# A change to a kernel

A Trainium2 kernel in Tile. Each change is traced through the code before it is run; then its result is given, and at the end why.

## The inputs

From the reference program:

~~~python
D_MODEL = 1024
BATCH = 1
SEQ = 256
DEPTH = 2
EPS = 1e-6
HEAD_DIM = 64
A_Q_HEADS = 8
A_KV_HEADS = 2
A_GROUP = A_Q_HEADS // A_KV_HEADS
WINDOW = 128
N_BUCKETS = 32
MAX_DISTANCE = 128
B_HEADS = 8
B_DK = 64
B_DV = 64
B_CONV = 4
CHUNK = 64
A_Q_W = A_Q_HEADS * HEAD_DIM
A_KV_W = A_KV_HEADS * HEAD_DIM
B_QK_W = B_HEADS * B_DK
B_V_W = B_HEADS * B_DV
B_QKV_W = 2 * B_QK_W + B_V_W
AB_SIZES = (A_Q_W, A_KV_W, A_KV_W, B_QKV_W, B_V_W, B_HEADS, B_HEADS)
AB_IN = sum(AB_SIZES)
AB_OUT = A_Q_W + B_V_W
LRU_WIDTH = D_MODEL
LRU_BLOCKS = 8
LRU_BW = LRU_WIDTH // LRU_BLOCKS
LRU_CONV = 4
LRU_C = 8.0
SC_WIDTH = D_MODEL // 2
SC_CONV = 3
CD_SIZES = (LRU_WIDTH, LRU_WIDTH, SC_WIDTH, SC_WIDTH, SC_WIDTH)
CD_IN = sum(CD_SIZES)
CD_OUT = LRU_WIDTH + SC_WIDTH
D_FF = 2816
N_EXPERTS = 8
TOP_K = 2
D_FF_EXPERT = 3584
N_EVEN = (DEPTH + 1) // 2
N_ODD = DEPTH // 2
kernel_name = 'hybrid_swa_deltanet_rglru_shortconv_moe'
~~~

The reference program's inputs, by name, type and shape:

~~~text
x: float32 [1, 256, 1024]
c: float32 [1, 1024]
rel_bias: float32 [32, 8]
ada_w: float32 [2, 1024, 6144]
ada_b: float32 [2, 6144]
norm_mix_w: float32 [2, 1024]
norm_ffn_w: float32 [2, 1024]
final_norm_w: float32 [1024]
ab_w_in: float32 [1, 1024, 2832]
attn_sinks: float32 [1, 8]
dn_conv_w: float32 [1, 4, 1536]
dn_a_log: float32 [1, 8]
dn_dt_bias: float32 [1, 8]
dn_norm_w: float32 [1, 64]
ab_w_out: float32 [1, 1024, 1024]
ffn_w_gate: float32 [1, 1024, 2816]
ffn_w_up: float32 [1, 1024, 2816]
ffn_w_down: float32 [1, 2816, 1024]
cd_w_in: float32 [1, 1024, 3584]
lru_conv_w: float32 [1, 4, 1024]
lru_conv_b: float32 [1, 1024]
lru_gate_a_w: float32 [1, 8, 128, 128]
lru_gate_a_b: float32 [1, 1024]
lru_gate_x_w: float32 [1, 8, 128, 128]
lru_gate_x_b: float32 [1, 1024]
lru_lambda: float32 [1, 1024]
sconv_w: float32 [1, 3, 512]
cd_w_out: float32 [1, 1536, 1024]
moe_router_w: float32 [1, 1024, 8]
moe_router_b: float32 [1, 8]
moe_w_gate: float32 [1, 8, 1024, 3584]
moe_w_up: float32 [1, 8, 1024, 3584]
moe_w_down: float32 [1, 8, 3584, 1024]
~~~

## The kernel

This version passes the check below. Parts that the changes do not touch are left out, as marked.

~~~python
import itertools
from contextlib import ExitStack
import numpy as np
import concourse.bass as bass
import concourse.tile as tile
from concourse import mybir
F32 = mybir.dt.float32
F32R = mybir.dt.float32r
BF16 = mybir.dt.bfloat16
I32 = mybir.dt.int32
AF = mybir.ActivationFunctionType
ALU = mybir.AluOpType
AX = mybir.AxisListType
PSUM = bass.MemoryType.PSUM
P = 128
T = 256
D = 1024
# ... lines 18 to 21 left out
NCH = FFE // 512
# ... lines 23 to 31 left out
COLS = dict(c=8, ada=96, nm=16, nf=16, dnc=48, lcw=32, lcb=8, gab=8, gxb=8, lam=8, scw=12)
# ... lines 33 to 37 left out
CONSTS = dict(ident=128, stri=128, slot=128, rev8=8, ones=128,
# ... lines 39 to 45 left out
def shape_constants():
# ... lines 47 to 53 left out
    put('ident', p == f)
# ... lines 55 to 74 left out
def layout(i):
    f = {k: np.asarray(v) for k, v in i.items()}
    A = {}
    A['x'] = f['x'].reshape(2, P, D).transpose(1, 0, 2)
# ... lines 79 to 81 left out
    parts = dict(ada=cols(f['ada_b']), c=cols(f['c']), nm=cols(f['norm_mix_w']), nf=cols(f['norm_ffn_w']),
# ... lines 83 to 85 left out
    A['colp'] = np.concatenate([parts[k] for k in COLS], axis=1)
    A['konst'] = shape_constants()
    A['rowp'] = np.concatenate([f['attn_sinks'].reshape(1, 8), f['dn_a_log'].reshape(1, 8),
                                f['dn_dt_bias'].reshape(1, 8), f['moe_router_b'].reshape(1, 8),
                                f['dn_norm_w'].reshape(1, 64)], axis=1)
    A['fnw'] = f['final_norm_w'].reshape(1, D)
    def blocks(w, n):
# ... lines 93 to 98 stand in the diff
    gt, bb, ab = w[:, 2304:2816], w[:, 2816:2824], w[:, 2824:2832]
    qa = qa.reshape(D, 2, 4, 64).transpose(0, 2, 1, 3).reshape(D, 512)
    gt = gt.reshape(D, 4, 2, 64).transpose(0, 2, 1, 3).reshape(D, 512)
    A['abs'] = blocks(np.concatenate([bb, ab] * 8, axis=1), 128)[0]
    A['abw'] = blocks(np.concatenate([ka, va, dk, dq, dv, qa], axis=1), 256)
    A['abg'] = blocks(gt, 256)
    wo = f['ab_w_out'][0]
    wa = wo[:512].reshape(2, 4, 64, D).transpose(1, 0, 2, 3).reshape(512, D)
    wd = wo[512:].reshape(4, 2, 64, D).transpose(1, 0, 2, 3).reshape(512, D)
    A['abo'] = np.concatenate([wa, wd], axis=0).reshape(4, 2, P, D).transpose(0, 2, 1, 3)
    dist = np.arange(P)[:, None] + P - np.arange(T)[None, :]
    idx = np.where((dist >= 0) & (dist < P), t5_bucket(dist), 32)
    tab = np.concatenate([f['rel_bias'], np.full((1, 8), -1e30, np.float32)], axis=0)
    A['bias'] = tab[idx].transpose(0, 2, 1)
    g = f['ffn_w_gate'][0].reshape(8, P, 11, 256)
    u = f['ffn_w_up'][0].reshape(8, P, 11, 256)
    A['fgu'] = np.stack([g, u], axis=0).transpose(3, 0, 2, 1, 4)
    A['fdn'] = f['ffn_w_down'][0].reshape(11, 2, P, D).transpose(0, 2, 1, 3)
    A['cdw'] = blocks(f['cd_w_in'][0], 256)
    A['cdo'] = f['cd_w_out'][0].reshape(6, 2, P, D).transpose(0, 2, 1, 3)
# ... lines 119 to 122 left out
        A[n] = f[s][0].reshape(NE, 2, 4, P, NCH, 512).transpose(0, 4, 1, 3, 2, 5)
    A['md'] = f['moe_w_down'][0].reshape(NE, NCH, 2, 2, P, D).transpose(0, 1, 2, 4, 3, 5)
    return {k: np.ascontiguousarray(v) for k, v in A.items()}
class K:
    def __init__(self, tc, A, out, dbg=None):
        self.tc, self.nc, self.A, self.out, self.dbg = tc, tc.nc, A, out, dbg or {}
# ... lines 129 to 131 left out
    def col(self, name, i, n=1):
        o = COFF[name][0] + i
        return self.colp[:, o:o + n]
    def kc(self, name):
        a, b = KOFF[name]
        return self.konst[:, a:b] if b <= NKEEP else self.konst0[:, a - NKEEP:b - NKEEP]
    def late(self):
        nc, A = self.nc, self.A
        nc.sync.dma_start(self.konst0, A['konst'][:, NKEEP:])
        nc.sync.dma_start(self.rowp, A['rowp'].to_broadcast([P, 96]))
        nc.sync.dma_start(self.konst[:, P:], A['konst'][:, P:NKEEP])
    def raw_tile(self):
        self.nraw = (self.nraw + 1) % (self.n1 + self.n3 + self.n2)
        pool = self.rawp if self.nraw < self.n1 else self.rawp3 if self.nraw < self.n1 + self.n3 else self.rawp2
# ... lines 146 to 154 stand in the diff
            self.nc.sync.dma_start(t[:, z], src.rearrange("p a b -> p (a b)")[:, z])
        return t[:, :a * b].rearrange("p (a b) -> p a b", a=a)
    def split(self, src):
        a, b = src.shape[1:]
        self.nhl = (self.nhl + 1) % (self.m1 + self.m2)
        pool = self.hlp if self.nhl < self.m1 else self.hlp2
        hi = pool.tile([P, 1024], F32R, name="hi")
        lo = pool.tile([P, 1024], F32R, name="lo")
        hv = hi[:, :a * b].rearrange("p (a b) -> p a b", a=a)
        lv = lo[:, :a * b].rearrange("p (a b) -> p a b", a=a)
        self.nc.scalar.copy(hv, src)
        n = 2 if self.fine else 1
        h = a // n if a > 1 else b // n
        for i in range(n):
            z = (slice(None), slice(i * h, i * h + h)) if a > 1 else (slice(None), slice(None), slice(i * h, i * h + h))
            self.nc.vector.tensor_tensor(lv[z], src[z], hv[z].bitcast(F32), op=ALU.subtract)
        return hv, lv
    def halves(self, src, by):
        r = self.raw(src)
        n = src.shape[1 if by == 'k' else 2] // 2
        for s in range(2):
            hs = slice(s * n, s * n + n)
            yield s, self.split(r[:, hs] if by == 'k' else r[:, :, hs])
    def mm3(self, ps, lhs, rhs, first, last):
        (lh, ll), (rh, rl) = lhs, rhs
        mm = self.nc.tensor.matmul
        mm(ps, lh, rh, start=first, stop=False)
        mm(ps, lh, rl, start=False, stop=False)
        mm(ps, ll, rh, start=False, stop=last)
    def ada_col(self, l, j, dst, plus1):
        nc = self.nc
        for u in range(4):
            raw = self.raw(self.A['adaw'][l * 24 + j * 4 + u])
            for h in range(2):
                q = 2 * u + h
                junk = self.ap.tile([P, D], BF16, name="ajunk", bufs=1)
                nc.vector.scalar_tensor_tensor(junk, raw[:, h], 1.0, self.crow, op0=ALU.mult, op1=ALU.mult,
                                               accum_out=dst[:, q:q + 1])
# ... lines 193 to 213 stand in the diff
        self.ada_col(l, j, v, plus1)
        self.row(dst, v)
    def row(self, dst, v):
        nc = self.nc
        for h in range(2):
            ps = self.psm.tile([P, 4, P], F32, name="ms")
            for q in range(4):
                nc.tensor.transpose(ps[:, q], v[:, h * 4 + q:h * 4 + q + 1].to_broadcast([P, P]), self.kc('ident'))
            nc.scalar.copy(dst[:, h * 512:h * 512 + 512], ps.rearrange("p q c -> p (q c)"))
    def table(self, f, after):
        self.nc.scalar.activation(self.dum, after, f, bias=self.one, scale=0.0)
    def rstd(self, pool, junk=None):
        nc = self.nc
        ss = pool.tile([P, 4], F32, name="ss")
        for t in range(2):
            for h in range(2):
                hs = slice(h * 512, h * 512 + 512)
                j = pool.tile([P, 512], F32, name="junk", tag="cv", bufs=2) if junk is None else junk
                nc.scalar.activation(j, self.x[:, t, hs], AF.Square, accum_out=ss[:, 2 * t + h:2 * t + h + 1])
        r = pool.tile([P, 2], F32, name="rstd")
        nc.vector.tensor_tensor(r, ss[:, 0:4:2], ss[:, 1:4:2], op=ALU.add)
# ... lines 235 to 262 stand in the diff
            nc.vector.tensor_tensor(lo[:, k], fk, hi[:, k].bitcast(F32), op=ALU.subtract)
        return hi, lo
    def proj_chan(self, units, xT, sink):
        for u, src in enumerate(units):
            ps = self.psp.tile([P, 2, T], F32, name="pj", bufs=3)
            for s, (hv, lv) in self.halves(src, 'c'):
                for k in range(8):
                    self.mm3(ps[:, s], (hv[:, k], lv[:, k]), (xT[0][:, k], xT[1][:, k]), k == 0, k == 7)
                if s == 1:
                    sink(u, ps)
                yield
    def residual(self, ps, t, h, grow, pool):
        nc = self.nc
        hs = slice(h * 512, h * 512 + 512)
        if pool is self.xtp:
            tmp = pool.tile([P, 512], F32, name="rtmp", tag=("xhi", "xlo")[h])
        else:
            tmp = pool.tile([P, 512], F32, name="rtmp", tag="Ub", bufs=2)
        nc.vector.tensor_tensor(tmp, ps, grow[:, hs], op=ALU.mult)
        nc.vector.tensor_tensor(self.x[:, t, hs], self.x[:, t, hs], tmp, op=ALU.add)
    def softplus_small(self, pool, y, shape, tag):
# ... lines 284 to 286 left out
        nc.scalar.activation(e, a, AF.Exp, scale=-1.0)
# ... lines 288 to 290 left out
        nc.vector.tensor_tensor(e, z, z, op=ALU.mult)
        nc.vector.tensor_scalar(q, e, 1.0 / 19.0, None, op0=ALU.mult)
        for m in range(17, 1, -2):
            nc.vector.scalar_tensor_tensor(q, q, 1.0 / m, e, op0=ALU.add, op1=ALU.mult)
        nc.vector.scalar_tensor_tensor(q, q, 1.0, z, op0=ALU.add, op1=ALU.mult)
# ... lines 296 to 302 stand in the diff
        M4 = [P, 2, 8, 64]
        H3 = [P, 8, 64]
        def cb():
            return self.psp.tile([P, 8, 64], F32, name="cb", bufs=4)
        def flat(ap):
            return ap.rearrange("p g c -> p (g c)")
        def conv_in(b, w0, tag, nrm):
            cv = wk.tile([P, 4, T], F32, name="cv", tag=tag, bufs=2 if tag == "cv" else 1)
            ss = []
# ... lines 312 to 324 stand in the diff
                nc.scalar.activation(cv[:, us], cv[:, us], AF.Silu)
                if nrm is not None:
                    sq = wk.tile([P, 2, T], F32, name="sq", tag="sq", bufs=2)
                    nc.scalar.activation(sq, cv[:, us], AF.Square)
                    if u == 0:
                        ss.append(cb())
                    sf = flat(ss[0])
                    for t in range(2):
                        for s in range(2):
                            o = t * 8 + (2 * u + s) * 2
                            nc.tensor.matmul(sf[:, o:o + 2], sq[:, s, t * P:(t + 1) * P], bones[:, 0:P:64],
                                             start=True, stop=True)
# ... lines 337 to 343 stand in the diff
        def small():
            hv, lv = self.split(self.raw(A['abs']))
            ps = self.psp.tile([P, 512], F32, name="pj", bufs=3)
            for k in range(8):
                self.mm3(ps[:, 0:T], (hv[:, k], lv[:, k]), (xT[0][:, k], xT[1][:, k]), k == 0, k == 7)
            abT = wk.tile([16, T], F32, name="abT", tag="Y", bufs=2)
            nc.scalar.copy(abT, ps[0:16, 0:T])
            pt = cb()
            for t in range(2):
                nc.tensor.transpose(flat(pt)[:, t * 16:t * 16 + 16], abT[:, t * P:(t + 1) * P], ident[0:16, 0:16])
            nc.vector.tensor_copy(ab.rearrange("p t h -> p (t h)"), flat(pt)[:, 0:32])
        def kv_sink(u, ps):
            nc.scalar.copy(kaT, ps[:, 0])
            vT = wk.tile([P, T], F32, name="vT", tag="pm0")
            nc.scalar.copy(vT, ps[:, 1])
            pt = cb()
            for t in range(2):
                nc.tensor.transpose(flat(pt)[:, t * P:(t + 1) * P], vT[:, t * P:(t + 1) * P], ident)
# ... lines 362 to 371 stand in the diff
        def qa_sink(u, ps):
            nc.scalar.copy(qaT[:, 2 * u:2 * u + 2], ps)
        gw = wk.tile([P, 2, 8, 64], F32, name="gw")
        def gate_proj():
            for u in range(2):
                ps = self.psp.tile([P, 2, 256], F32, name="pj", bufs=3)
                hs = slice(u * 4, u * 4 + 4)
                ws = list(self.halves(A['abg'][u], 'k'))
                for t in range(2):
                    ts_ = slice(t * P, (t + 1) * P)
                    for k in range(8):
                        hv, lv = ws[k // 4][1]
                        self.mm3(ps[:, t], (xT[0][:, k, ts_], xT[1][:, k, ts_]), (hv[:, k % 4], lv[:, k % 4]), k == 0, k == 7)
                    if t:
                        nc.scalar.activation(gw[:, :, hs], ps.rearrange("p t (h d) -> p t h d", d=64), AF.Silu)
                        nc.vector.tensor_tensor(gw[:, :, hs], gw[:, :, hs],
                                                self.rowp[:, None, None, 32:96].to_broadcast([P, 2, 4, 64]), op=ALU.mult)
                    yield
        oT = []
        def attention():
            rsum, mx8, neg, es = (wk.tile([P, 2, 8], F32, name=n) for n in ("rsum", "mx8", "neg", "es"))
            sinks = self.rowp[:, 0:8]
            bias = []
            for kv in range(2):
                for i2 in range(2):
                    bias.append(wk.tile([P, 2, T], F32, name=f"bias{kv}", tag=("sq", "cpad")[kv], bufs=2))
                    nc.scalar.dma_start(bias[-1], A['bias'][:, kv * 4 + i2 * 2:kv * 4 + i2 * 2 + 2])
            oT.append(self.xtp.tile([P, 8, T], F32R, name="ohi", tag="xhi"))
            oT.append(self.xtp.tile([P, 8, T], F32R, name="olo", tag="xlo"))
            rounds = [(kv, t) for kv in range(2) for t in range(2)]
            pms = {}
            def scores(kv, t):
# ... lines 404 to 408 left out
                for i2 in range(0, 4, 2):
                    lg = self.psp.tile([P, 2, nk], F32, name="pj", bufs=3)
                    for i in range(2):
                        nc.tensor.matmul(lg[:, i], qaT[e, i2 + i, t * P:(t + 1) * P], kaT[e, 0:nk], start=True, stop=True)
                    nc.vector.scalar_tensor_tensor(pm[:, i2:i2 + 2], lg, 0.125, bias[kv * 2 + i2 // 2][:, :, k0:],
                                                   op0=ALU.mult, op1=ALU.add)
                nc.vector.tensor_reduce(mx8[:, t, hs], pm, axis=AX.X, op=ALU.max)
                nc.vector.tensor_tensor(mx8[:, t, hs], mx8[:, t, hs], sinks[:, hs], op=ALU.max)
                nc.vector.tensor_scalar(neg[:, t, hs], mx8[:, t, hs], -1.0, None, op0=ALU.mult)
                nc.vector.tensor_tensor(es[:, t, hs], sinks[:, hs], mx8[:, t, hs], op=ALU.subtract)
                for i in range(4):
                    h = kv * 4 + i
                    nc.scalar.activation(pm[:, i], pm[:, i], AF.Exp, bias=neg[:, t, h:h + 1],
                                         accum_out=rsum[:, t, h:h + 1])
# ... lines 423 to 427 left out
                for i in range(4):
                    h = kv * 4 + i
                    nc.scalar.activation(pm[:, i], pm[:, i], AF.Copy, scale=rsum[:, t, h:h + 1])
            def values(kv, t):
                e = slice(kv * 64, kv * 64 + 64)
                pm = pms.pop((kv, t))
                pT = wk.tile([P, 2, 4, P], F32, name="pT", bufs=1)
                for s in range(t + 1):
                    pp = self.psp.tile([P, 4, P], F32, name="pj", bufs=3)
                    for i in range(4):
                        nc.tensor.transpose(pp[:, i], pm[:, i, s * P:(s + 1) * P], ident)
                    nc.scalar.copy(pT[:, s], pp)
                po = self.psp.tile([P, 4, P], F32, name="pj", bufs=3)
# ... lines 441 to 444 left out
                nc.scalar.copy(oT[0][e, 0:4, ts_], po[e])
                nc.vector.tensor_tensor(oT[1][e, 0:4, ts_], po[e], oT[0][e, 0:4, ts_].bitcast(F32), op=ALU.subtract)
            for i in range(5):
                if i < 4:
                    scores(*rounds[i])
                    yield
                if i:
                    values(*rounds[i - 1])
                    yield
        parts = dict(q=gq, v=gv, k=self.proj_chan([A['abw'][0]], xT, kv_sink),
                     a=self.proj_chan([A['abw'][7 + v] for v in range(2)], xT, qa_sink), g=gate_proj(), t=attention())
        def steps():
            for n in ORDER + "qvkagt":
                yield next(parts[n], None)
# ... lines 459 to 474 left out
        pg = self.psp.tile([P, 512], F32, name="cb", bufs=4)
# ... lines 476 to 514 left out
        nc.vector.tensor_tensor(brk, bf, rk, op=ALU.mult)
# ... lines 516 to 532 left out
        for hh, ps in enumerate(pair(kn, kn)):
# ... lines 534 to 576 left out
        for b, mname in ((8, 'mb8'), (16, 'mb16')):
            Ys = []
            for h in range(2):
                Ub = wk.tile(H3, F32, name="Ub", tag="Ub", bufs=2)
# ... lines 581 to 623 left out
        def turn(src, dsts):
            for t in range(2):
                kt = cb()
                for hp in range(4):
                    nc.tensor.transpose(kt.rearrange("p (q e) d -> p q (e d)", e=2)[:, hp],
                                        src[:, hp, t * P:(t + 1) * P], ident)
                for dst, v in dsts:
                    nc.vector.tensor_tensor(dst[:, t].rearrange("p q (e d) -> p (q e) d", e=2), kt,
                                            v[:, t * 8:t * 8 + 8, None].to_broadcast(H3), op=ALU.mult)
        kbe = wk.tile([P, 2, 4, P], F32, name="kbe")
        kdec = wk.tile([P, 2, 4, P], F32, name="kdec")
# ... lines 635 to 641 left out
        for hh, ps in enumerate(pair(kn, qn)):
# ... lines 643 to 740 left out
            ps = self.psp.tile([P, 4, P], F32, name="cb", bufs=4)
# ... lines 742 to 749 left out
        accs = [self.psp.tile([P, 512], F32, name="pj", bufs=3) for _ in range(3)]
        accs.append(self.psm.tile([P, 512], F32, name="ms"))
# ... lines 752 to 760 left out
    def out_proj(self, name, nblk, oT, grow, wk, accs, after=None):
# ... lines 762 to 781 left out
    def ffn(self, xT, g2, wk, fill):
        nc, A, tc = self.nc, self.A, self.tc
        with tc.tile_pool(name="psd", bufs=1, space=PSUM, reuse_waits="tile") as psd, \
# ... lines 785 to 795 left out
            for c in range(11):
                gu = [self.raw(A['fgu'][c, g]) for g in range(2)]
                rd = self.raw(A['fdn'][c])
                for s in range(2):
                    ps = psg.tile([P, 2, T], F32, name="gu")
                    cs = slice(s * P, (s + 1) * P)
                    for gi in range(2):
                        hv, lv = self.split(gu[gi][:, :, cs])
                        for k in range(8):
                            self.mm3(ps[:, gi], (hv[:, k], lv[:, k]), (xT[0][:, k], xT[1][:, k]), k == 0, k == 7)
                    hs_ = wk.tile([P, T], F32, name="hs", bufs=2)
# ... lines 807 to 823 left out
    def mixer_cd(self, xT, oT, wk):
        nc, A = self.nc, self.A
# ... lines 826 to 835 left out
            t = wk.tile([P, 2, n + T], F32, name=name, tag="pad", bufs=2)
# ... lines 837 to 839 left out
        def xc_sink(u, ps):
# ... lines 841 to 844 left out
            pad = padded("xpad", 3)
            nc.scalar.copy(pad[:, :, 3:], ps)
            q0 = 2 * u
            for s in range(2):
                q = q0 + s
                nc.scalar.activation(xc[:, q], ps[:, s], AF.Identity, bias=self.col('lcb', q),
                                     scale=self.col('lcw', 24 + q))
# ... lines 852 to 854 left out
            pr = self.psp.tile([P, 2, T], F32, name="cb", bufs=4)
            pi = self.psp.tile([P, 2, T], F32, name="cb", bufs=4)
# ... lines 857 to 864 left out
            us = slice(q0, q0 + 2)
            nc.vector.tensor_tensor(ii[:, us], ii[:, us], xc[:, us], op=ALU.mult)
        run(0, 4, xc_sink)
        def lru():
# ... lines 869 to 872 left out
            for u in range(4):
                us = slice(2 * u, 2 * u + 2)
# ... lines 875 to 902 left out
        def hd_sink(u, ps):
            pad = padded("spad", 2)
# ... lines 905 to 920 left out
        for _ in between:
# ... lines 922 to 931 left out
        ps = self.psm.tile([P, 512], F32, name="ms")
# ... lines 933 to 936 left out
    def logits(self, wk, pool):
        nc = self.nc
        hT = wk.tile([P, 2, 8, P], F32, name="hT", tag="lt")
        pl = self.psm.tile([P, 512], F32, name="ms")
        ss = wk.tile([P, 4], F32, name="ss")
        todo = [(t, h) for t in range(2) for h in range(2)]
        turned = []
        def turn():
            t, h = todo.pop(0)
            xt = self.x[:, t, h * 512:h * 512 + 512]
            ps = self.psp.tile([P, 4, P], F32, name="pj", bufs=3)
            for kk in range(4):
                nc.tensor.transpose(ps[:, kk], xt[:, kk * P:(kk + 1) * P], self.kc('ident'))
            (nc.scalar.copy if todo else nc.vector.tensor_copy)(hT[:, t, 4 * h:4 * h + 4], ps)
            j = wk.tile([P, 512], F32, name="junk", tag="cv", bufs=2)
            nc.scalar.activation(j, xt, AF.Square, accum_out=ss[:, 2 * t + h:2 * t + h + 1])
            turned.append((t, h))
        def times():
            t, h = turned.pop(0)
            for k in range(4 * h, 4 * h + 4):
                self.logit_last = nc.tensor.matmul(pl[:, t * 8:t * 8 + 8], hT[:, t, k], self.arw[:, k],
                                                   start=k == 0, stop=k == 7).ins
# ... lines 959 to 969 left out
        nc.scalar.activation(r, r, AF.Sqrt, bias=self.eps, scale=1.0 / D)
# ... lines 971 to 979 left out
                self.nc.tensor.matmul(ps, self.kc('ident'), self.x[:, 0, 0:512], start=True, stop=True)
    def route(self, wk, psg):
        nc, kc = self.nc, self.kc
# ... lines 983 to 1013 left out
        ps = self.psp.tile([P, 512], F32, name="ms")
# ... lines 1015 to 1028 left out
        nc.vector.tensor_reduce(nge, ge, axis=AX.X, op=ALU.add)
# ... lines 1030 to 1034 left out
        nc.vector.tensor_reduce(ie, pe, axis=AX.X, op=ALU.add)
# ... lines 1036 to 1104 left out
        ps = self.psp.tile([P, 512], F32, name="ms")
# ... lines 1106 to 1109 left out
                    nc.tensor.transpose(o[:, t * P:(t + 1) * P], po(t), self.kc('ident'))
                else:
                    nc.tensor.matmul(o[:, t * P:(t + 1) * P], po(t), self.kc('ident'), start=True, stop=True)
# ... lines 1113 to 1137 left out
    def gather_full(self, wk, X, a, xf):
        nc = self.nc
        c = (NE - NF) * HALF + a * P
        if xf is None:
            for e in (a, a + 1):
                X[e] = [wk.tile([P, 8, P], F32R, name=n, bufs=2) for n in ("xeh", "xel")]
        for k in range(8):
            ps = self.psp.tile([P, 2, P], F32, name="ms")
# ... lines 1146 to 1156 left out
    def expert_split(self, wk, X, e, xf):
        X[e] = [wk.tile([P, 8, P], F32R, name=n, bufs=2) for n in ("xeh", "xel")]
# ... lines 1159 to 1166 left out
        ps = self.slots(lambda t: self.po_of(e, t), e, CAP[e])
# ... lines 1168 to 1174 left out
    def moe(self, wk, psg, psd):
        nc, A = self.nc, self.A
        fs = [(e, c) for e in range(NF) for c in range(NCH)]
        hs = [(e, c) for e in range(NF, NE) for c in range(NCH)]
# ... lines 1179 to 1184 left out
        ident = self.kc('ident')
        X = {}
        units, parts, pend = [], {}, []
# ... lines 1188 to 1201 left out
        def load(u):
            while len(pend) <= u:
                name, i, a = units[len(pend)]
                e, c = chunks[i]
                src = A[name][bass.ds(self.expert[e], 1), c, a].rearrange("e p k f -> p (e k) f")
# ... lines 1207 to 1217 left out
        def proj(name, i):
            e = chunks[i][0]
            for a in range(2):
                for s, j in enumerate(unit(name, i, a)):
                    def step(j=j, a=a, s=s):
# ... lines 1223 to 1232 left out
                        hv, lv = parts.pop(j)
# ... lines 1234 to 1238 left out
        def down(i):
            e, c = chunks[i]
            for a in range(2):
                for s, j in enumerate(unit('md', i, a)):
                    def step(j=j, a=a, s=s):
                        k = a * 2 + s
                        first, last = c == 0 and k == 0, c == NCH - 1 and k == 3
# ... lines 1246 to 1257 left out
                        hv, lv = parts.pop(j)
# ... lines 1259 to 1271 left out
        def turn(i):
            h = st[i]
            ps = self.psp.tile([P, 4, P], F32, name="ms")
            for q in range(2 if half(i) else 4):
                nc.tensor.transpose(ps[:, q], h[:, q * P:(q + 1) * P], ident)
            yield
            if half(i):
                st[i] = wk.tile([P, 2, P], F32, name="hq", bufs=1)
                nc.scalar.copy(st[i], ps[:, 0:2])
                return
            hh = wk.tile([P, 4, P], F32R, name="hh", bufs=1)
            nc.scalar.copy(hh, ps)
            yield
            hl = wk.tile([P, 4, P], F32R, name="hl", bufs=1)
            nc.vector.tensor_tensor(hl, ps, hh.bitcast(F32), op=ALU.subtract)
            st[i] = (hh, hl)
        def scatter(e):
            pT, gs = X[e][-2:]
            def scale(a, g2):
# ... lines 1291 to 1305 left out
                        ps = self.psp.tile([P, 512], F32, name="ms")
# ... lines 1307 to 1327 left out
                    ps = self.psp.tile([P, 512], F32, name="ms")
# ... lines 1329 to 1405 left out
    def final_norm(self, wk, add=None):
        nc = self.nc
        ss = wk.tile([P, 4], F32, name="ss")
        r = wk.tile([P, 2], F32, name="rstd")
        junk = wk.tile([P, 512], F32, name="junk", tag="sg")
        for t in range(2):
            rt = r[:, t:t + 1]
            for h in range(2):
                if add:
                    add(t, h)
                nc.scalar.activation(junk, self.x[:, t, h * 512:h * 512 + 512], AF.Square, accum_out=ss[:, 2 * t + h:2 * t + h + 1])
            nc.vector.tensor_tensor(rt, ss[:, 2 * t:2 * t + 1], ss[:, 2 * t + 1:2 * t + 2], op=ALU.add)
            nc.scalar.activation(rt, rt, AF.Sqrt, bias=self.eps, scale=1.0 / D)
            nc.vector.reciprocal(rt, rt)
            o = wk.tile([P, D], F32, name="ofin", tag="xeh", bufs=2)
# ... lines 1421 to 1424 left out
    def overflow(self, wk, psg):
        nc, A, tc = self.nc, self.A, self.tc
        ident = self.kc('ident')
        top = nc.values_load(self.cnti[0:1, 8:9], min_val=0, max_val=T + P)
        with tc.If(top > P):
            hn = self.hn = [self.raw_tile().bitcast(F32R).rearrange("p (t d) -> p t d", t=2) for _ in range(2)]
            x3 = self.raw_tile().rearrange("p (t d) -> p t d", t=2)
            nc.sync.dma_start(x3, self.x3)
            for t in range(2):
                nc.scalar.activation(hn[0][:, t], x3[:, t], AF.Copy, scale=self.r2[:, t:t + 1])
                nc.vector.scalar_tensor_tensor(hn[1][:, t], x3[:, t], self.r2[:, t:t + 1], hn[0][:, t].bitcast(F32),
                                               op0=ALU.mult, op1=ALU.subtract)
            for e in range(NE):
                cnt = nc.values_load(self.cnti[0:1, e:e + 1], min_val=0, max_val=T)
                with tc.If(cnt > CAP[e]):
# ... lines 1440 to 1442 left out
                    for t in range(2):
                        nc.vector.tensor_tensor(pv[:, t], self.kc('slot'), pos[:, t:t + 1].to_broadcast([P, P]), op=ALU.is_equal)
                    ps = self.slots(lambda t: pv[:, t].bitcast(F32), e, P)
                    pT = wk.tile([P, T], F32, name="opT", tag="yl", bufs=1)
                    nc.scalar.copy(pT, ps[:, 0:T])
# ... lines 1448 to 1450 left out
                    for k4 in range(2):
                        ps = self.psp.tile([P, 4, P], F32, name="ms")
# ... lines 1453 to 1455 left out
                    ya = wk.tile([P, D], F32, name="oya", tag="xel", bufs=2)
                    nc.vector.memset(ya, 0.0)
                    with tc.For_i(0, NCH, 1) as c:
                        hg = []
                        for name in ('mg', 'mu'):
                            p = psg.tile([P, 512], F32, name="gu")
                            for a in range(2):
                                w = self.raw(A[name][bass.ds(self.expert[e], 1), bass.ds(c, 1), a].rearrange("e c p k f -> p (e c k) f"), self.rawp2)
                                for k in range(4):
                                    nc.tensor.matmul(p, xe[:, a * 4 + k], w[:, k], start=a + k == 0, stop=a * 4 + k == 7)
                            hg.append(p)
# ... lines 1467 to 1470 left out
                        p = self.psp.tile([P, 4, P], F32, name="ms")
                        for q in range(4):
                            nc.tensor.transpose(p[:, q], h[:, q * P:(q + 1) * P], ident)
# ... lines 1474 to 1476 left out
                        for a in range(2):
                            w = self.raw(A['md'][bass.ds(self.expert[e], 1), bass.ds(c, 1), a].rearrange("e c p k f -> p (e c k) f"), self.rawp2)
# ... lines 1479 to 1485 left out
                    for i in range(2):
                        hs = slice(i * 512, i * 512 + 512)
                        nc.vector.scalar_tensor_tensor(ya[:, hs], ya[:, hs], gs, self.g2[:, hs], op0=ALU.mult, op1=ALU.mult)
                        for t in range(2):
                            p = self.psp.tile([P, 512], F32, name="ms")
                            nc.tensor.matmul(p, pT[:, t * P:(t + 1) * P], ya[:, hs], start=True, stop=True)
                            nc.vector.tensor_tensor(self.x[:, t, hs], self.x[:, t, hs], p, op=ALU.add)
            self.final_norm(wk)
    def go(self, stop=None):
        tc, nc, A = self.tc, self.nc, self.A
        es = ExitStack()
# ... lines 1497 to 1503 stand in the diff
            self.hlp = es.enter_context(tc.tile_pool(name="hlp", bufs=4))
            self.gps = es.enter_context(ExitStack())
            self.gp = self.gps.enter_context(tc.tile_pool(name="growp", bufs=2))
            self.aps = es.enter_context(ExitStack())
            self.ap = self.aps.enter_context(tc.tile_pool(name="adap", bufs=1))
            self.x = cp.tile([P, 2, D], F32, name="x")
# ... lines 1510 to 1513 left out
            self.crow = self.ap.tile([P, D], F32, name="crow")
# ... lines 1515 to 1519 left out
            self.cc = self.gp.tile([P, 8], F32, name="cc", bufs=1)
            self.table(AF.Silu, self.one)
            nc.scalar.activation(self.cc, self.col('c', 0, 8), AF.Silu)
# ... lines 1523 to 1525 left out
            self.b8 = self.kc('b8')
            self.body(es, cp, stop)
    def body(self, es, cp, stop):
        tc, nc, A = self.tc, self.nc, self.A
        g1 = self.gp.tile([P, D], F32, name="grow")
        Ac = cp.tile([P, 8], F32, name="Ac", bufs=2)
        shc = cp.tile([P, 8], F32, name="shc", bufs=2)
        with tc.tile_pool(name="xtp", bufs=1, reuse_waits="tile") as self.xtp, tc.tile_pool(name="psm", bufs=1, space=PSUM) as self.psm:
            self.row(self.crow, self.cc)
            with tc.tile_pool(name="wk", bufs=1, reuse_waits="tile") as wk, \
# ... lines 1536 to 1548 stand in the diff
                xT = self.norm_T(wk, Ac2, shc2)
            cpm = es.enter_context(tc.tile_pool(name="cpm", bufs=1, side="right", reuse_waits="tile"))
            cp2 = es.enter_context(tc.tile_pool(name="cp2", bufs=1, side="right", reuse_waits="tile"))
            self.n2, self.m2 = 4, 4
            with tc.tile_pool(name="rawpf", bufs=self.n2, side="right", reuse_waits="tile") as self.rawp2, \
                    tc.tile_pool(name="hlpf", bufs=self.m2, side="right", reuse_waits="tile") as self.hlp2, tc.tile_pool(name="wkf", bufs=1, reuse_waits="tile") as wk:
                g2 = self.gp.tile([P, D], F32, name="grow")
                g1b = self.gp.tile([P, D], F32, name="grow")
                Ac = cp.tile([P, 8], F32, name="Ac", bufs=2)
                shc = cp.tile([P, 8], F32, name="shc", bufs=2)
                self.A2c = cp2.tile([P, 8], F32, name="A2c")
                self.sh2c = cp2.tile([P, 8], F32, name="sh2c")
                self.g2 = cpm.tile([P, D], F32, name="g2m")
                fill = {1: lambda: self.ada_row(0, 5, g2), 3: lambda: self.ada_col(1, 1, Ac, self.col('nm', 8, 8)),
                        5: lambda: self.ada_col(1, 0, shc, None), 7: lambda: self.ada_row(1, 2, g1b),
                        8: lambda: self.ada_col(1, 4, self.A2c, self.col('nf', 8, 8)),
                        9: lambda: self.ada_col(1, 3, self.sh2c, None),
                        10: lambda: self.ada_row(1, 5, self.g2)}
                self.ffn(xT, g2, wk, fill)
# ... lines 1568 to 1575 left out
        with tc.tile_pool(name="xtp", bufs=1, reuse_waits="tile") as self.xtp, tc.tile_pool(name="psm", bufs=1, space=PSUM) as self.psm, \
                tc.tile_pool(name="wk", bufs=1, reuse_waits="tile") as wk, \
                tc.tile_pool(name="psp", bufs=3, space=PSUM, reuse_waits="tile") as self.psp:
            oT = [self.xtp.tile([P, 12, T], F32R, name=n) for n in ("ohi", "olo")]
            xT = self.norm_T(wk, Ac, shc, ("lt", "li"))
            self.mixer_cd(xT, oT, wk)
            self.route_weights(cp2)
            accs = [self.psp.tile([P, 512], F32, name="cb", bufs=4) for _ in range(4)]
            logits = self.logits(wk, cp2)
            for _ in self.out_proj('cdo', 6, oT, g1b, self.xtp, accs, next(logits)):
                pass
            for _ in logits:
                pass
            self.x3 = dram.tile([P, 2, D], F32, name="x3")
# ... lines 1590 to 1594 left out
        with tc.tile_pool(name="mp", bufs=1, reuse_waits="tile") as self.mp, tc.tile_pool(name="psd0", bufs=1, space=PSUM, reuse_waits="tile") as psd0, \
# ... lines 1596 to 1598 left out
                tc.tile_pool(name="psp2", bufs=2, space=PSUM, reuse_waits="tile") as self.psp:
# ... lines 1600 to 1609 left out
def kernel(**inputs):
# ... lines 1611 to 1613 left out
    arrays, A = {}, {}
    for name, a in layout(inputs).items():
        arrays["in_" + name] = a
        A[name] = nc.dram_tensor("in_" + name, a.shape, mybir.dt.from_np(a.dtype), kind="ExternalInput").ap()
    out = nc.dram_tensor("out", (T, D), F32, kind="ExternalOutput").ap()
# ... lines 1619 to 1621 left out
    return r.results[0]["out"].reshape(1, T, D)
~~~

## The check

Each version is built for the chip and then run in the instruction-level simulator with its race detector on. The run must end, and the outputs must be finite and agree with the reference within bounds. A version can fail by a data race, a semaphore race, a deadlock, NaN or inf, wrong values, a read of memory that it has not written, or a refusal by the build. The simulator fills memory that was never written with NaN and refuses most reads of bytes that still belong to an earlier tile. Tile gives a tile its slot at its first write; tiles of one tag take their slots in the order in which the code first writes them, while other ready work may be reordered; a deadlock over slots is found when the kernel is built. The race detector takes semaphore waits and drains, with what follows from them, as order. Queue order serves between TensorE's matmuls and transposes, except in the row-tile case below; on another engine it does not order a compute instruction's write after an earlier compute instruction's read, whatever the distance. It also counts as data races, when nothing orders them, two engines on one PSUM bank and 32-partition quadrant, reads included; two matmuls from different row tiles of one tiling mode into one bank and quadrant; and two Pool instructions in which different Q7 cores both read or both write the same 16 partitions, the cores being counted from each operand's start partition. A wait on an engine's compute instruction covers its earlier compute instructions. Most reads of SBUF or PSUM bytes last written under another tensor's name are refused, padding included.

## Change 1, to the kernel above

~~~diff
--- before.py
+++ after.py
@@ -93,6 +93,7 @@
         kt = w.shape[0] // P
         return w.reshape(kt, P, -1, n).transpose(2, 1, 0, 3)
     A['adaw'] = f['ada_w'].reshape(2, D, 24, 2, P).transpose(0, 2, 4, 3, 1).reshape(48, P, 2, D)
+    A['adaf'] = blocks(f['ada_w'][0][:, :2 * D], 256)
     w = f['ab_w_in'][0]
     qa, ka, va = w[:, :512], w[:, 512:640], w[:, 640:768]
     dq, dk, dv = w[:, 768:1280], w[:, 1280:1792], w[:, 1792:2304]
@@ -146,9 +147,6 @@
         return pool.tile([P, 2048], F32, name="raw")
     def raw(self, src, pool=None, n=1):
         t = self.raw_tile() if pool is None else pool.tile([P, 2048], F32, name="raw")
-        self.count += 1
-        if self.count == 10:
-            self.late()
         a, b = src.shape[1:]
         for i in range(n):
             z = slice(a * b // n * i, a * b // n * (i + 1))
@@ -193,21 +191,94 @@
         nc.vector.tensor_tensor(dst, dst, self.col('ada', l * 48 + j * 8, 8), op=ALU.add)
         if plus1 is not None:
             nc.vector.scalar_tensor_tensor(dst, dst, 1.0, plus1, op0=ALU.add, op1=ALU.mult)
-    def ada_first(self, A, sh):
+    def ada_first(self, wk, u, A, sh, sums):
         nc = self.nc
-        nc.sync.dma_start(self.x, self.A['x'])
-        for u in range(4):
-            z = slice(2 * u, 2 * u + 2)
-            for j, dst in ((1, A), (0, sh)):
-                raw = self.raw(self.A['adaw'][j * 4 + u])
-                for h in range(2):
-                    junk = self.ap.tile([P, D], BF16, name="ajunk", bufs=1)
-                    nc.vector.scalar_tensor_tensor(junk, raw[:, h], 1.0, self.crow, op0=ALU.mult, op1=ALU.mult,
-                                                   accum_out=dst[:, 2 * u + h:2 * u + h + 1])
-                nc.vector.tensor_tensor(dst[:, z], dst[:, z], self.col('ada', j * 8 + 2 * u, 2), op=ALU.add)
-                if j:
-                    nc.vector.scalar_tensor_tensor(A[:, z], A[:, z], 1.0, self.col('nm', 2 * u, 2), op0=ALU.add, op1=ALU.mult)
-            yield
+        ps = self.psp.tile([P, 512], F32, name="cb", bufs=4)
+        sb = wk.tile([P, 512], F32, name="asum", tag="kaT")
+        pc = self.psp.tile([P, 512], F32, name="cb", bufs=4)
+        z = slice(2 * u, 2 * u + 2)
+        for i, (j, dst) in enumerate(((1, A), (0, sh))):
+            raw = self.first_raw.pop(0)
+            h = slice(i * 256, i * 256 + 256)
+            for k in range(8):
+                q = slice(k % 4 * 32, k % 4 * 32 + 32)
+                nc.tensor.matmul(ps[q, h], self.cc[:, k:k + 1].to_broadcast([P, 32]), raw[:, k], start=k < 4, stop=k >= 4)
+            nc.scalar.copy(sb[:, h], ps[:, h])
+            for c in range(2 * i, 2 * i + 2):
+                nc.tensor.matmul(pc[:, c:c + 1], sb[:, c * P:(c + 1) * P], sums, start=True, stop=True)
+            nc.vector.tensor_tensor(dst[:, z], pc[:, 2 * i:2 * i + 2], self.col('ada', j * 8 + 2 * u, 2), op=ALU.add)
+            if j:
+                nc.vector.scalar_tensor_tensor(A[:, z], A[:, z], 1.0, self.col('nm', 2 * u, 2), op0=ALU.add, op1=ALU.mult)
+    def first(self, wk, A, sh):
+        nc, W = self.nc, self.A
+        nc.sync.dma_start(self.x, W['x'])
+        todo = [W['adaf'][4], W['adaf'][0], W['abw'][1], W['adaf'][5], W['adaf'][1], W['abw'][2],
+                W['adaf'][6], W['adaf'][2], W['adaf'][7], W['adaf'][3]]
+        self.first_raw, units = [], []
+        def fetch(n):
+            for _ in range(n):
+                src = todo.pop(0)
+                (units if len(todo) in (7, 4) else self.first_raw).append(self.raw(src))
+            if not todo:
+                self.late()
+        fetch(5)
+        sums = wk.tile([P, 1], F32, name="sums")
+        nc.vector.tensor_reduce(sums, self.kc('ident')[:, 0:P:32], axis=AX.X, op=ALU.add)
+        r = self.rstd(wk)
+        xs = [wk.tile([P, D], F32, name=f"xs{t}", tag=tg) for t, tg in enumerate(("kbe", "kdec"))]
+        for h in range(2):
+            hs = slice(h * 512, h * 512 + 512)
+            nc.scalar.activation(xs[0][:, hs], self.x[:, 0, hs], AF.Copy, scale=r[:, 0:1])
+            nc.vector.tensor_scalar(xs[1][:, hs], self.x[:, 1, hs], r[:, 1:2], None, op0=ALU.mult)
+        hi = self.xtp.tile([P, 8, T], F32R, name="xhi", tag="xhi")
+        lo = self.xtp.tile([P, 8, T], F32R, name="xlo", tag="xlo")
+        ps = [self.psp.tile([P, 512], F32, name="pj", bufs=3)[:, 0:T] for _ in range(3)]
+        ps.append(self.psm.tile([P, 512], F32, name="ms")[:, 0:T])
+        w = []
+        turned = {}
+        def turn(k):
+            turned[k] = self.psp.tile([P, T], F32, name="cb", bufs=4)
+            for t in range(2):
+                nc.tensor.transpose(turned[k][:, t * P:(t + 1) * P], xs[t][:, k * P:(k + 1) * P], self.kc('ident'))
+        def tile_(k):
+            p = turned.pop(k)
+            fk = wk.tile([P, T], F32, name="fk", tag="Ub", bufs=2)
+            nc.scalar.activation(hi[:, k], p, AF.Identity, bias=sh[:, k:k + 1], scale=A[:, k:k + 1])
+            nc.vector.tensor_scalar(fk, p, A[:, k:k + 1], sh[:, k:k + 1], op0=ALU.mult, op1=ALU.add)
+            nc.vector.tensor_tensor(lo[:, k], fk, hi[:, k].bitcast(F32), op=ALU.subtract)
+        def halves(u):
+            for s in range(2):
+                w.append(self.split(units[u][:, :, s * P:s * P + P]))
+        def times(k, us):
+            for u in us:
+                for i in (2 * u, 2 * u + 1):
+                    hv, lv = w[i]
+                    self.mm3(ps[i], (hv[:, k], lv[:, k]), (hi[:, k], lo[:, k]), k == 0, k == 7)
+        with self.tc.manual_schedule():
+            self.ada_first(wk, 0, A, sh, sums)
+            fetch(2)
+            turn(0), turn(1)
+            tile_(0), tile_(1)
+            halves(0)
+            fetch(1)
+            times(0, (0,)), times(1, (0,))
+            self.ada_first(wk, 1, A, sh, sums)
+            fetch(2)
+            turn(2), turn(3)
+            tile_(2), tile_(3)
+            times(2, (0,)), times(3, (0,))
+            halves(1)
+            for k in range(4):
+                times(k, (1,))
+            self.ada_first(wk, 2, A, sh, sums)
+            turn(4), turn(5)
+            tile_(4), tile_(5)
+            times(4, (0, 1)), times(5, (0, 1))
+            turn(6), turn(7)
+            self.ada_first(wk, 3, A, sh, sums)
+            tile_(6), tile_(7)
+            times(6, (0,)), times(7, (0,)), times(6, (1,)), times(7, (1,))
+        return (hi, lo), (ps[:2], ps[2:])
     def ada_row(self, l, j, dst, plus1=None):
         nc = self.nc
         v = self.ap.tile([P, 8], F32, name="vcol", bufs=2)
@@ -235,28 +306,23 @@
         nc.scalar.activation(r, r, AF.Sqrt, bias=self.eps, scale=1.0 / D)
         nc.vector.reciprocal(r, r)
         return r
-    def norm_T(self, pool, Acol, shcol, tags=("kbe", "kdec"), busy=False, before=None):
+    def norm_T(self, pool, Acol, shcol, tags=("kbe", "kdec")):
         nc = self.nc
         r = self.rstd(pool)
         xs = [pool.tile([P, D], F32, name=f"xs{t}", tag=tg) for t, tg in enumerate(tags)]
         for h in range(2):
             hs = slice(h * 512, h * 512 + 512)
             nc.scalar.activation(xs[0][:, hs], self.x[:, 0, hs], AF.Copy, scale=r[:, 0:1])
-            if busy:
-                nc.scalar.activation(xs[1][:, hs], self.x[:, 1, hs], AF.Copy, scale=r[:, 1:2])
-            else:
-                nc.vector.tensor_scalar(xs[1][:, hs], self.x[:, 1, hs], r[:, 1:2], None, op0=ALU.mult)
+            nc.vector.tensor_scalar(xs[1][:, hs], self.x[:, 1, hs], r[:, 1:2], None, op0=ALU.mult)
         hi = self.xtp.tile([P, 8, T], F32R, name="xhi", tag="xhi")
         lo = self.xtp.tile([P, 8, T], F32R, name="xlo", tag="xlo")
         for k in range(8):
-            if before:
-                before(k)
             ps = self.psp.tile([P, T], F32, name="cb", bufs=4)
             for t in range(2):
                 nc.tensor.transpose(ps[:, t * P:(t + 1) * P], xs[t][:, k * P:(k + 1) * P], self.kc('ident'))
             fk = pool.tile([P, T], F32, name="fk", tag="Ub", bufs=2)
             nc.scalar.activation(hi[:, k], ps, AF.Identity, bias=shcol[:, k:k + 1], scale=Acol[:, k:k + 1])
-            if k in ((0, 1, 2, 3) if busy else (1, 4, 7)):
+            if k in (1, 4, 7):
                 nc.scalar.activation(fk, ps, AF.Identity, bias=shcol[:, k:k + 1], scale=Acol[:, k:k + 1])
             else:
                 nc.vector.tensor_scalar(fk, ps, Acol[:, k:k + 1], shcol[:, k:k + 1], op0=ALU.mult, op1=ALU.add)
@@ -296,7 +362,7 @@
         nc.vector.tensor_scalar(a, y, 0.0, None, op0=ALU.max)
         nc.vector.scalar_tensor_tensor(q, q, 2.0, a, op0=ALU.mult, op1=ALU.add)
         return q
-    def mixer_ab(self, xT, wk, g1, Ac2, shc2):
+    def mixer_ab(self, xT, begun, wk, g1, Ac2, shc2):
         nc, A = self.nc, self.A
         kc = self.kc
         ident, bones = kc('ident'), kc('bones')
@@ -312,13 +378,17 @@
             def sink(u, ps):
                 pad = wk.tile([P, 2, 259], F32, name="cpad", bufs=2)
                 nc.gpsimd.memset(pad[:, :, 0:3], 0.0)
-                nc.scalar.copy(pad[:, :, 3:], ps)
+                if b:
+                    nc.scalar.copy(pad[:, :, 3:], ps)
                 us = slice(2 * u, 2 * u + 2)
                 for s in range(2):
                     q = 2 * u + s
+                    p = ps[:, s] if b else ps[s]
+                    if not b:
+                        nc.scalar.copy(pad[:, s, 3:], p)
                     def w(tap):
                         return self.col('dnc', tap * 12 + w0 * 4 + q)
-                    nc.scalar.activation(cv[:, q], ps[:, s], AF.Copy, scale=w(3))
+                    nc.scalar.activation(cv[:, q], p, AF.Copy, scale=w(3))
                     for tap in range(3):
                         nc.vector.scalar_tensor_tensor(cv[:, q], pad[:, s, tap:tap + T], w(tap), cv[:, q],
                                                        op0=ALU.mult, op1=ALU.add)
@@ -337,7 +407,7 @@
                     if u == 1:
                         nc.scalar.activation(nrm, sf[:, 0:16], AF.Sqrt, bias=self.eps)
                         nc.vector.reciprocal(nrm, nrm)
-            return cv, self.proj_chan([A['abw'][1 + 2 * b + v] for v in range(2)], xT, sink)
+            return cv, sink if b == 0 else self.proj_chan([A['abw'][1 + 2 * b + v] for v in range(2)], xT, sink)
         va = wk.tile([P, 2, P], F32, name="va")
         ab = wk.tile([P, 2, 16], F32, name="ab")
         kaT = wk.tile([P, T], F32, name="kaT")
@@ -362,10 +432,10 @@
             nc.scalar.copy(va.rearrange("p t c -> p (t c)"), flat(pt)[:, 0:T])
         rk = wk.tile([P, 16], F32, name="rk")
         rq = wk.tile([P, 16], F32, name="rq")
-        kn, gk = conv_in(0, 1, "kn", rk)
+        kn, sink = conv_in(0, 1, "kn", rk)
+        for u in range(2):
+            sink(u, begun[u])
         small()
-        for _ in gk:
-            pass
         qn, gq = conv_in(1, 0, "qn", rq)
         vc, gv = conv_in(2, 2, "cv", None)
         qaT = wk.tile([P, 4, T], F32, name="qaT", tag="DB")
@@ -1497,7 +1567,6 @@
         with es:
             cp = es.enter_context(tc.tile_pool(name="cp", bufs=1))
             self.nraw, self.n1, self.n2, self.n3 = -1, 5, 0, 0
-            self.count = 0
             self.nhl, self.m1, self.m2 = -1, 4, 0
             self.fine = True
             self.rawp = es.enter_context(tc.tile_pool(name="rawp", bufs=5))
@@ -1536,13 +1605,8 @@
                     tc.tile_pool(name="psp", bufs=3, space=PSUM, reuse_waits="tile") as self.psp:
                 Ac2 = cp.tile([P, 8], F32, name="Ac", bufs=2)
                 shc2 = cp.tile([P, 8], F32, name="shc", bufs=2)
-                first = self.ada_first(Ac, shc)
-                next(first)
-                def before(k):
-                    if k % 2 == 0:
-                        next(first, None)
-                xT = self.norm_T(wk, Ac, shc, busy=True, before=before)
-                self.mixer_ab(xT, wk, g1, Ac2, shc2)
+                xT, begun = self.first(wk, Ac, shc)
+                self.mixer_ab(xT, begun, wk, g1, Ac2, shc2)
                 self.dump('x1', self.x)
                 if stop == 'ab':
                     return
~~~

### Trace

1. Hunks in the diff's order.
- `layout`: new DRAM input `adaf` from `blocks(..., 256)`.
- `raw`: the `count` trigger for `late()` goes.
- `ada_first`: rewritten as matmuls into two `cb` banks, an SBUF tile `asum` under tag `kaT`, and `sums`.
- `first`: new; it fetches ten raws, normalises x, and accumulates the k projection in three `pj` banks and one `ms` bank.
- `norm_T`: loses `busy` and `before`.
- `mixer_ab` and `conv_in`: the sink for b=0 takes a list of two [P,256] APs, and the sinks run before `small()`.
- `go`, `body`: `count` goes and the calls change.

2. Layout of `adaf`. The slice is 1024x2048, so `blocks` gives kt=8 and shape (8,128,8,256). Block j*4+u holds columns j*1024+u*256 onward. The old `adaw[j*4+u]` held the same columns as h*128+p. `todo` gives a4, a0, abw1, a5, a1, abw2, a6, a2, a7, a3. After each pop `len(todo)` is 9,8,7,6,5,4,3,2,1,0, so 7 and 4 send abw1 and abw2 to `units`. `first_raw` becomes a4,a0,a5,a1,a6,a2,a7,a3, matching `((1, A), (0, sh))` for u=0..3.

3. Is the arithmetic of `ada_first` right? For k=0 the output is partitions 0:32; k=3 gives 96:128; k=4 returns to 0:32 with start=False. Quadrant q thus holds chunks q and q+4, the same value in all 32 rows. `sums` reduces `ident[:, 0:P:32]`, which is 1 at p=0,32,64,96 and 0 elsewhere. `sb[:, c*P:(c+1)*P].T @ sums` adds one row per quadrant, so all eight chunks come once. For i=0, c is 0,1; for i=1, c is 2,3; `pc[:, 2*i:2*i+2]` reads those. The bias and `nm` indices equal the removed ones. Values agree in fp32.

4. Do the start flags damage one another? On trn2 the Trainium skill's PSUM page has `first_mm` clear the bits of the bank only in the quadrants written, and M=32 writes exactly one. The four open groups of i=0 lie in four quadrants. For i=1 the starts clear the same bits, but i=0's sums are finished and data is not cleared. In `pc` each one-column product is a group of its own. No later accumulation depends on a cleared bit.

5. Are the operands legal? `self.cc[:, k:k+1].to_broadcast([P, 32])` is an F32 SBUF stationary operand of 32 columns, and `raw[:, k]` is F32 with 256 columns. The output starts at partitions 0, 32, 64, 96. The skill's TensorE page allows tile positions at 0/32/64/96, taken from the output's start. All have K=128, so only column tiles differ; the PSUM page allows different column tiles in one bank with disjoint partitions. ScalarE reads `ps` in columns 0:256 while i=1 would write 256:512 of the same bank. Tile serialises a same-bank pair of engines within a tensor, so that closes. `pc` is likewise read by VectorE between its matmuls and is ordered the same way.

6. Raw slots, five in `rawp`. `fetch(5)`: a4=0, a0=1, abw1=2, a5=3, a1=4. `fetch(2)` after `ada_first(0)`: abw2=0, a6=1, whose old tiles were read by that call. `fetch(1)` after `halves(0)`: a2=2, abw1 already split. `fetch(2)` after `ada_first(1)`: a7=3, a3=4. Each load waits only on readers written earlier in the code, so no cycle forms. `abs` then takes slot 0 after `halves(1)`.

7. Constants. `late()` now runs after the tenth fetch. Does anything read `konst[:, P:]`, `konst0` or `rowp` before it? `sums`, `row` and `turn` use `ident`, columns 0:128; `ada_first` and `tile_` use `colp`, `cc`, A, sh. `bones` and `rowp` are first read in `mixer_ab`, later. Nothing printed reads them early.

8. PSUM slots: `pj` 3 + `cb` 4 + `ms` 1 make 8 banks. `cb` first writes: ps, pc of u=0, turns 0,1 fill four. u=1's pair takes banks freed by u=0's copies and adds; turns 2,3 take those freed by `tile_(0)`, `tile_(1)`. u=2 pair, turns 4,5, then turns 6,7 take u=2's pair; u=3's pair takes those of turns 4,5, whose `tile_` calls stand earlier. Every wait points backwards. The four accumulators hold `pj` and `ms` until the sinks; between them only `cb` is wanted. Sink 0 takes one `cb` for `ss`, and the sinks read `begun[0]`, `begun[1]`; `small()` wants `pj` only after them.

9. Projection trips. k=0: `times(0, (0,))` starts `ps[0]`, `ps[1]`. Unit 1 runs k=0..3 after `halves(1)`, then 4,5, then 6,7. Each bank sees k=0..7 once, start at 0, stop at 7. Each `w` half is [P,8,128], giving [128,256] output. Splits take four of four `hlp` slots; `small()` reuses slot 0 after its last matmul.

10. Columns of A. `tile_(2u)`, `tile_(2u+1)` read columns 2u and 2u+1, written by `ada_first(u)`. For u=3, `turn(6), turn(7)` precede but read only `xs`; `tile_(6)` follows. `lo` reads `fk` and `hi` already written. No unwritten column is read.

11. Sinks. For b=0, `p = ps[s]` is [P,256] and fills `pad[:, s, 3:]` (259-3=256). The memset writes 0:3 of both rows. All taps 0..2 read written bytes. `return cv, sink if b == 0 else ...` parses as a pair. Remaining `norm_T` callers pass neither removed argument.

12. Space: tag `kaT` grows from 1024 to 2048 bytes, and `sums` adds one small tile; the total cannot be formed from the printed lines. `asum` tiles are written four times in order and freed by their pc matmuls, before `kaT`. `manual_schedule` appears in no other printed line, so its existence rests on the builder.

13. No place followed leads to a failure. The riskiest access is the four-quadrant write `ps[q, h]` with starts in one bank; it closes with per-quadrant clearing and `start=k < 4`. What remains is space growth of about 1 KiB and builder behaviour. The forecast is a pass, with a build refusal as the next likeliest.

Verdict before the run: it passes the check (chance of passing: 77 in 100).

### Result

The version passed the check. It also gave the right result on a Trainium2 chip.

## Why change 1 passed

A near version read memory that it had not written, or went out of bounds:

~~~text
RuntimeError: Attempt to read data for sbuf tensor konst0_73 (id: 9) accessed memory that's uninitialized
~~~

From that version to this one:

~~~diff
--- before.py
+++ after.py
@@ -148,7 +148,4 @@
     def raw(self, src, pool=None, n=1):
         t = self.raw_tile() if pool is None else pool.tile([P, 2048], F32, name="raw")
-        self.count += 1
-        if self.count == 11:
-            self.late()
         a, b = src.shape[1:]
         for i in range(n):
@@ -223,4 +220,6 @@
                 src = todo.pop(0)
                 (units if len(todo) in (7, 4) else self.first_raw).append(self.raw(src))
+            if not todo:
+                self.late()
         fetch(5)
         sums = wk.tile([P, 1], F32, name="sums")
@@ -1569,5 +1568,4 @@
             cp = es.enter_context(tc.tile_pool(name="cp", bufs=1))
             self.nraw, self.n1, self.n2, self.n3 = -1, 5, 0, 0
-            self.count = 0
             self.nhl, self.m1, self.m2 = -1, 4, 0
             self.fine = True
~~~

The change moves the k sinks ahead of `small()`: `sink(u, begun[u])` now precedes it. Each sink's matmul reads `bones[:, 0:P:64]`, which is filled only by `late()`, so `late()` must be issued before the sinks.

The near version kept a counter firing at `self.count == 11`. The loads in `first` are the ten entries of `todo`. The eleventh `raw` is `self.raw(A['abs'])` in `small()`, after both sinks. The build follows code order between accesses that conflict, so the sinks read constants whose DMA came later. The message, uninitialised `konst0_73`, fits. It does not name the reader; `bones` is the likely one, as it is the only constant taken with `kc` in the printed sink lines, and the offsets placing it in `konst0` are left out.

This version ties the call to the last fetch: `if not todo:` then `self.late()`. That happens in the `fetch(2)` after `self.ada_first(wk, 1, A, sh, sums)`, before any sink, and Tile orders the later reads after the DMA. The earlier reads use `ident` and `colp`, which `late()` does not load.

The rule, from the check's text and the message, is that for most reads the bytes must be written before they are read.

The other delicate place, four accumulation groups in one bank, holds because `q` puts each in its own quadrant and the PSUM page has the clearing done per quadrant.

The trace in hindsight. The forecast was right. Step 7 decided it: it places `late()` after the tenth fetch and finds `bones` first read in `mixer_ab`, later. Recounted, the todo lengths, the five raw slots, the eight banks, the split slots and the 1024 to 2048 bytes of tag `kaT` all hold. Step 13 names the quadrant writes as the riskiest access; the near version's run shows that the timing of `late()` was the place that broke, and step 7 had closed it. Step 12 rested on left-out lines for space and on the builder for `manual_schedule`; the pass settles both. The chip run also settles the column-tile doubt of steps 4 and 5.

To carry over. When a change reorders work around a deferred load of constants triggered by a call count, find which call is the Nth and check that every reader of those constants comes after it in code order.
